# A change to a kernel

A Trainium2 kernel in Tile for eight cores. Each change is traced through the code before it is run; then its result is given, and at the end why.

## The inputs

From the reference program:

~~~python
D_MODEL = 2048
BATCH = 1
SEQ = 512
DEPTH = 1
HEAD_DIM = 128
ROPE_THETA = 10000.0
BLOCK = 128
A_PATTERNS = ((128, 1), (512, 4), (2048, 16))
A_HEADS_PER_GROUP = 4
A_GROUPS = len(A_PATTERNS)
A_HEADS = A_HEADS_PER_GROUP * A_GROUPS
A_QKV = A_HEADS * HEAD_DIM
A_OUT = A_HEADS_PER_GROUP * HEAD_DIM
B_Q_HEADS = 8
B_KV_HEADS = 2
B_GROUP = B_Q_HEADS // B_KV_HEADS
B_WINDOW = 128
B_Q = B_Q_HEADS * HEAD_DIM
B_KV = B_KV_HEADS * HEAD_DIM
IN_COLS = 3 * A_QKV + B_Q + 2 * B_KV + 2 * D_MODEL
PEER_HEADS = 8
PEER_QDIM = 256
PEER_HALF = PEER_QDIM // 2
N_KEYS = 128
N_EXPERTS = N_KEYS * N_KEYS
PEER_TOPK = 16
PEER_CHUNK = 128
PLE_DIM = 256
LN_EPS = 1e-5
DN_ALPHA = (2 * DEPTH) ** 0.25
DN_BETA = (8 * DEPTH) ** -0.25
kernel_name = "hybrid_dilated_swa_peer_deepnorm"
_drawn_inputs = setup_float32
def setup_float32(seed: int = 0) -> dict:
    key = jax.random.key(0)
    ks = jax.random.split(key, 18)
    f = jnp.float32
    def nrm(k, shape, scale):
        return jax.random.normal(k, shape, f) * scale
    return {
        "x": nrm(ks[0], (BATCH, SEQ, D_MODEL), 1.0),
        "p": nrm(ks[1], (DEPTH, BATCH, SEQ, PLE_DIM), 1.0),
        "w_in": nrm(ks[2], (DEPTH, D_MODEL, IN_COLS), D_MODEL ** -0.5),
        "sinks": nrm(ks[3], (DEPTH, B_Q_HEADS), 0.5),
        "w_branch_a": nrm(ks[4], (DEPTH, A_OUT, D_MODEL), A_OUT ** -0.5),
        "w_branch_b": nrm(ks[5], (DEPTH, B_Q, D_MODEL), B_Q ** -0.5),
        "w_out": nrm(ks[6], (DEPTH, D_MODEL, D_MODEL), DN_BETA * D_MODEL ** -0.5),
        "ln1_g": 1.0 + nrm(ks[7], (DEPTH, D_MODEL), 0.02),
        "ln1_b": nrm(ks[8], (DEPTH, D_MODEL), 0.02),
        "peer_wq": nrm(ks[9], (DEPTH, D_MODEL, PEER_HEADS * PEER_QDIM), D_MODEL ** -0.5),
        "peer_subkeys": nrm(ks[10], (DEPTH, PEER_HEADS, 2, N_KEYS, PEER_HALF), PEER_HALF ** -0.5),
        "peer_u": nrm(ks[11], (DEPTH, N_EXPERTS, D_MODEL), D_MODEL ** -0.5),
        "peer_v": nrm(ks[12], (DEPTH, N_EXPERTS, D_MODEL), DN_BETA * PEER_HEADS ** -0.5),
        "ple_gate": nrm(ks[13], (DEPTH, D_MODEL, D_MODEL), D_MODEL ** -0.5),
        "ple_proj": nrm(ks[14], (DEPTH, PLE_DIM, D_MODEL), DN_BETA * PLE_DIM ** -0.5),
        "ln2_g": 1.0 + nrm(ks[15], (DEPTH, D_MODEL), 0.02),
        "ln2_b": nrm(ks[16], (DEPTH, D_MODEL), 0.02),
    }
def setup_float32(seed=0):
    import zlib
    import numpy as np
    out = dict(_drawn_inputs(seed))
    spreads = {}
    factors = {'sinks': 8.0, 'ln2_g': 2.748, 'ln2_b': 2.901}
    for name, (base, spread) in spreads.items():
        noise = np.random.default_rng([zlib.crc32(name.encode()), seed]).standard_normal(out[name].shape)
        drawn = base * np.exp(spread * noise) if base else spread * noise
        out[name] = __import__('jax').numpy.asarray(drawn.astype(out[name].dtype))
    for name, factor in factors.items():
        out[name] = (out[name] * factor).astype(out[name].dtype)
    return out
def setup_inputs():
    return {k: jnp.asarray(v).astype(jnp.bfloat16) for k, v in setup_float32(0).items()}
~~~

## The kernel

This version passes the check below. Parts that the changes do not touch are left out, as marked.

~~~python
import numpy as np
import concourse.bass as bass
import concourse.tile as tile
from concourse import mybir
from concourse.kernels.custom_comms import mesh
BF = mybir.dt.bfloat16
F32 = mybir.dt.float32
U32 = mybir.dt.uint32
ALU = mybir.AluOpType
ACTF = mybir.ActivationFunctionType
AX = mybir.AxisListType
RG = [list(range(8))]
ALPHA = float(2.0 ** 0.25)
SCALE = float(128.0 ** -0.5)
NEG = -1e30
ALL = ("core_a", "core_b", "hbm")
def input_shard_spec():
    return {
        "sinks": (None, ALL),
        "w_branch_a": (None, None, ALL),
        "w_branch_b": (None, None, ALL),
        "w_out": (None, ALL, None),
# ... lines 23 to 29 left out
def _tables():
# ... lines 31 to 39 left out
    ma = np.zeros((2, 128, 1408), np.float32)
    for p in range(2):
        def g0(rel):
            d = (2 * i + p)[:, None] - (128 * rel + 2 * (blk % 64) + np.where(blk < 64, p, 1 - p))[None, :]
            return (d >= 0) & (d <= 128)
# ... lines 45 to 48 left out
        ma[p] = np.where(np.concatenate(ok, 1), 0.0, NEG)
    dq = off[:, None] - off[None, :]
    mb = np.where(np.concatenate([(dq + 128 >= 0) & (dq + 128 <= 127), (dq >= 0)], 1), 0.0, NEG)
# ... lines 52 to 54 left out
    iota = np.tile(np.arange(128, dtype=np.float32)[None, :], (128, 1))
    return rope, ma, mb.astype(np.float32), np.concatenate([ident, swap, ones, iota], 1)
def kernel(tc, ins, outs):
# ... lines 58 to 62 left out
    rope_d = nc.inline_tensor(rope_np.astype(bf), name="rope_tab")
    ma_d = nc.inline_tensor(ma_np.astype(bf), name="mask_a")
    mb_d = nc.inline_tensor(mb_np.astype(bf), name="mask_b")
    c_d = nc.inline_tensor(c_np.astype(bf), name="consts")
    pid = nc.partition_id()
    par = pid % 2
    slot = pid // 2
    kvh = pid // 4
    x_d = ins["x"][0]
    w_d = ins["w_in"][0]
    with ExitStack() as es:
        cst = es.enter_context(tc.tile_pool(name="cst", bufs=1))
        blk = es.enter_context(tc.tile_pool(name="blk", bufs=19))
        b8 = es.enter_context(tc.tile_pool(name="b8", bufs=6))
        wk = es.enter_context(tc.tile_pool(name="wk", bufs=2))
        ps = es.enter_context(tc.tile_pool(name="ps", bufs=2, space=bass.MemoryType.PSUM))
        flip = [0]
        def evac(out, in_, scale=None, act=False):
            flip[0] += 1
            if act or flip[0] % 2:
                if scale is None:
                    nc.scalar.copy(out, in_)
                else:
                    nc.scalar.mul(out, in_, scale)
            else:
                if scale is None:
                    nc.vector.tensor_copy(out, in_)
                else:
                    nc.vector.tensor_scalar(out, in_, scale, None, ALU.mult)
        def mm():
            return ps.tile([128, 512], F32, name="mm", tag="mm", bufs=4)
        def aux():
            return ps.tile([128, 512], F32, name="aux", tag="aux", bufs=2)
        def auxt():
            return ps.tile([128, 8, 128], BF, name="auxt", tag="aux", bufs=2)
        def utr():
            return ps.tile([128, 8, 128], BF, name="utr", tag="utr", bufs=2)
        def b4(shape, dt, name):
            return blk.tile(shape, dt, name=name, tag="blk")
        def t8(shape, dt, name):
            return b8.tile(shape, dt, name=name, tag="b8")
        def sm2(shape, dt, name):
            return wk.tile(shape, dt, name=name, tag="t2", bufs=6)
        def a2a(out, in_):
            mesh.tile_mesh_alltoall_device(tc, out, in_, replica_groups=RG)
        def ag(out, in_):
            mesh.tile_mesh_allgather_device(tc, out, in_, "R p f -> S p R f", replica_groups=RG)
        with tc.manual_schedule(engines={mybir.EngineType.PE}):
            clock = [0.0]
            later = []
            def after(delay, cost, fn):
                later.append((clock[0] + delay, len(later), cost, fn))
            def due(limit):
                while True:
                    ready = [e for e in later if e is not None and e[0] <= limit]
                    if not ready:
                        return
                    e = min(ready, key=lambda z: (z[0], z[1]))
                    later[e[1]] = None
                    clock[0] = max(clock[0], e[0]) + e[2]
                    e[3]()
            def pe(cost, fn, arrive=0.0):
                due(max(clock[0], arrive))
                clock[0] = max(clock[0], arrive)
                fn()
                clock[0] += cost
            fillers = []
            def hold(dst, src):
                nc.vector.tensor_copy(dst, src)
            def fill():
                while any(e is not None for e in later):
                    nxt = min(e[0] for e in later if e is not None)
                    if nxt <= clock[0] or not fillers:
                        due(max(nxt, clock[0]))
                    else:
                        cost, fn = fillers.pop(0)
                        fn()
                        clock[0] += cost
            cc = cst.tile([128, 512], BF, name="cc")
# ... lines 142 to 144 left out
            for tb in range(4):
                t = b4([128, 2048], BF, "xr")
                nc.sync.dma_start(out=t[:], in_=x_d[tb * 128:(tb + 1) * 128, :])
                xr.append(t)
            wqd = []
            v = w_d[:, bass.ds(pid * 512, 512)].rearrange("(k p) c -> p k c", p=128)
            for h in range(4):
                t = b4([128, 4, 512], BF, "wqd")
                nc.sync.dma_start(out=t[:], in_=v[:, h * 4:(h + 1) * 4, :])
                wqd.append(t)
            def load_mat(col):
                t = b4([128, 16, 128], BF, "wm")
                nc.sync.dma_start(out=t[:], in_=w_d[:, bass.ds(col, 128)].rearrange("(k p) c -> p k c", p=128))
                return t
            w_sn = load_mat(4096 + pid * 128 + kvh * 1024)
            w_qB = load_mat(4608 + pid * 128)
            def load_pair(dram, src=None):
                res = []
                v = dram.rearrange("(k p) c -> p k c", p=128)
                for h in range(2):
                    t = b4([128, 8, 256], BF, "wpair")
                    if src is not None:
                        hold(t[0:1, 0, 0:1], src)
                    nc.sync.dma_start(out=t[:], in_=v[:, h * 8:(h + 1) * 8, :])
                    res.append(t)
                return lambda k, c: res[k // 8][:, k % 8, c * 128:(c + 1) * 128]
            gw = [load_pair(w_d[:, bass.ds(6144 + n * 2048 + pid * 256, 256)]) for n in range(2)]
            xT = [t8([128, 8, 512], BF, "xT") for _ in range(2)]
            def x_block(tb):
                for h in range(2):
                    t = utr()
                    for k in range(8):
                        nc.tensor.transpose(t[:, k, :], xr[tb][:, (h * 8 + k) * 128:(h * 8 + k + 1) * 128], ident)
                    ov = xT[h][:].rearrange("p k (a m) -> p k a m", a=2)[:, :, :, tb * 64:(tb + 1) * 64]
                    evac(ov, t[:].rearrange("p k (m a) -> p k a m", a=2))
            for tb in range(4):
                pe(1.1, lambda tb=tb: x_block(tb), 4.5 + 1.7 * tb)
            rp = b4([128, 2, 1024], BF, "rp")
            hold(rp[0:1, :, 0:1024:256], xT[0][0:1, 0:2, 192:196])
            nc.scalar.dma_start(out=rp[:, :, 0:512], in_=rope_d[:, :, :].rearrange("a p t -> p a t"))
            nc.scalar.dma_start(out=rp[:, :, 512:768], in_=rope_d[:, :, bass.ds(par * 256, 256)].rearrange("a p t -> p a t"))
            nc.scalar.dma_start(out=rp[:, :, 768:1024], in_=rope_d[:, :, bass.ds(256 - par * 256, 256)].rearrange("a p t -> p a t"))
            mb = cst.tile([128, 256], BF, name="mb")
            nc.scalar.dma_start(out=mb[:], in_=mb_d[:, :])
            snk_b = cst.tile([128, 1], BF, name="snk_b")
            nc.scalar.dma_start(out=snk_b[:], in_=ins["sinks"][0:1, :].to_broadcast([128, 1]))
            ma = b4([128, 1408], BF, "ma")
            hold(ma[0:1, 0:1], xT[0][0:1, 0, 192:193])
            nc.scalar.dma_start(out=ma[:], in_=ma_d[bass.ds(par, 1), :, :].rearrange("a p t -> p (a t)"))
            snk = cst.tile([128, 2], F32, name="snk")
            nc.vector.tensor_scalar(snk[:, 0:1], snk_b[:], 1.0 / SCALE, None, ALU.mult)
            nc.vector.tensor_copy(snk[:, 1:2], snk_b[:])
            xm = cst.tile([128, 16, 64], BF, name="xm")
            for h in range(2):
                nc.vector.tensor_copy(xm[:, h * 8:(h + 1) * 8, :], xT[h][:, :, bass.ds(pid * 64, 64)])
            iot = cst.tile([128, 128, 8], BF, name="iot")
            nc.vector.tensor_copy(iot[:], iota.unsqueeze(2).to_broadcast([128, 128, 8]))
            iota8 = iot[:]
            def xall(k):
                return xT[k // 8][:, k % 8, :]
            uts, urs = [], []
            def u_fetch(src=None):
                if len(urs) < 16:
                    ec = len(urs)
                    ur = wk.tile([128, 2048], BF, name="ur", tag="ur", bufs=3)
                    if src is not None:
                        hold(ur[0:1, 0:1], src)
                    nc.sync.dma_start(out=ur[:], in_=ins["peer_u"][0][ec * 128:(ec + 1) * 128, :])
                    urs.append(ur)
            def u_load(act=False):
                ec = len(uts)
                ut = b4([128, 16, 128], BF, "ut")
                uts.append(ut)
                for h in range(2):
                    t = utr()
                    for k in range(8):
                        nc.tensor.transpose(t[:, k, :], urs[ec][:, (h * 8 + k) * 128:(h * 8 + k + 1) * 128], ident)
                    evac(ut[:, h * 8:(h + 1) * 8, :], t[:], act=act)
                u_fetch()
            wo, wbr = [], []
            lnr = cst.tile([64, 128], BF, name="lnr")
            def late_loads(src):
# ... lines 227 to 240 left out
                for _ in range(3):
                    u_fetch(src)
            zs = t8([128, 8, 512], BF, "zs")
            zr = t8([128, 8, 512], BF, "zr")
            zsn = cst.tile([128, 512], BF, name="zsn")
            zrn = t8([128, 8, 512], BF, "zrn")
            def quad(j):
                q = mm()
                for k in range(16):
                    nc.tensor.matmul(q[:], wqd[k // 4][:, k % 4, j * 128:(j + 1) * 128], xall(k), start=k == 0, stop=k == 15)
                nc.scalar.copy(zs[:, 2 * j, :], q[:])
                nc.vector.tensor_copy(zs[:, 2 * j + 1, 0:256], q[:, 256:512])
                nc.vector.tensor_copy(zs[:, 2 * j + 1, 256:512], q[:, 0:256])
            def single(w, dst):
                q = mm()
                for k in range(16):
                    nc.tensor.matmul(q[:], w[:, k, :], xall(k), start=k == 0, stop=k == 15)
                nc.scalar.copy(dst, q[:])
            zq = cst.tile([128, 512], BF, name="zq")
            for j in range(4):
                pe(4.2, lambda j=j: quad(j), 11.0 + 2.0 * j)
            a2a(zr[:], zs[:])
            pe(4.2, lambda: single(w_sn, zsn[:]), 19.0)
            ag(zrn[:], zsn[:])
            pe(4.2, lambda: single(w_qB, zq[:]), 22.0)
            def blocks(ap):
                return ap.rearrange("p (b a m) -> p a b m", b=4, a=2)
            def halves(ap):
                return ap.rearrange("p (a b m) -> p a b m", a=2, b=4)
            def roped(src, tab, dst, in_blocks):
                n, w = src.shape[1], src.shape[2]
                a = wk.tile([128, 2, 768], BF, name="ra", tag="ra")
# ... lines 273 to 275 left out
                def second():
                    for c0 in range(0, n * w, 512):
                        m = min(512, n * w - c0)
                        r = aux()
                        nc.tensor.matmul(r[:, 0:m], ident, a[:, 0, c0:c0 + m], start=True, stop=False)
                        nc.tensor.matmul(r[:, 0:m], swap, a[:, 1, c0:c0 + m], start=False, stop=True)
                        if in_blocks:
                            nc.scalar.copy(blocks(dst), halves(r[:]))
                        else:
                            nc.scalar.copy(dst[:, c0:c0 + m], r[:, 0:m])
                after(1.3, n * w * 0.001, second)
            def tokens_major(src, n, o):
                t = auxt()
                for b in range(n):
                    nc.tensor.transpose(t[:, b, :], src[:, b * 128:(b + 1) * 128], ident)
                nc.scalar.copy(o[:], t[:, 0:n, :])
            tab_t, tab_o, tab_ox = rp[:, :, 0:512], rp[:, :, 512:768], rp[:, :, 512:1024]
            qB = cst.tile([128, 512], BF, name="qB")
            kB = cst.tile([128, 512], BF, name="kB")
            vB = cst.tile([128, 4, 128], BF, name="vB")
            qAt = cst.tile([128, 768], BF, name="qAt")
            kA0 = cst.tile([128, 512], BF, name="kA0")
            kA12 = cst.tile([128, 512], BF, name="kA12")
            vA0 = cst.tile([128, 4, 128], BF, name="vA0")
            vA1 = cst.tile([128, 2, 128], BF, name="vA1")
            vA2 = cst.tile([128, 2, 128], BF, name="vA2")
            zf = zrn[:].rearrange("p r t -> p (r t)")
            def consume_a():
                roped(zr[:, 3:4, :], tab_ox, kA0[:], True)
                roped(zr[:, 0:3, 0:256], tab_o, qAt[:], False)
                roped(zr[:, 4:6, 0:256], tab_o, kA12[:], False)
                late_loads(zr[0:1, 0, 0:1])
                v_ = sm2([128, 512], BF, "v_")
                nc.vector.tensor_copy(blocks(v_[:]), halves(zr[:, 6, :]))
                after(1.5, 0.3, lambda: tokens_major(v_[:], 4, vA0))
                after(0.5, 0.15, lambda: tokens_major(zr[:, 7, 0:256], 2, vA1))
            def consume_b():
                roped(zq[:].unsqueeze(1), tab_t, qB[:], True)
                kz = sm2([128, 512], BF, "kz")
# ... lines 315 to 324 left out
            def nat(t, b):
                return t[:, b * 128:(b + 1) * 128]
            def attend(kind, pieces, mask, init, dst, done=None):
                n = len(pieces)
                w = n * 128
                sm = wk.tile([128, 896], F32, name="sm", tag="w4", bufs=3)
                mx = wk.tile([128, 5], F32, name="mx", tag="mx", bufs=6)
                for c0 in range(0, n, 4):
                    s = mm()
                    m1 = min(n, c0 + 4)
                    for m in range(c0, m1):
                        nc.tensor.matmul(s[:, (m - c0) * 128:(m - c0 + 1) * 128], pieces[m][0], pieces[m][1], start=True, stop=True)
                    last = m1 == n
                    sl = slice(c0 * 128, m1 * 128)
                    nc.vector.tensor_tensor_reduce(sm[:, sl], s[:, 0:(m1 - c0) * 128], mask[:, sl], 1.0, init if c0 == 0 else mx[:, 4:5],
                                                   ALU.add, ALU.max, mx[:, 0:1] if last else mx[:, 4:5])
                nc.vector.tensor_scalar(mx[:, 1:2], mx[:, 0:1], -SCALE, None, ALU.mult)
                pb = sm2([128, 896], BF, "pb")
                nc.scalar.activation(pb[:, 0:w], sm[:, 0:w], ACTF.Exp, bias=mx[:, 1:2], scale=SCALE, accum_out=mx[:, 2:3])
                if kind == "b":
                    nc.scalar.activation(mx[:, 3:4], snk[:, 1:2], ACTF.Exp, bias=mx[:, 1:2])
                    nc.vector.tensor_tensor(mx[:, 2:3], mx[:, 2:3], mx[:, 3:4], ALU.add)
                nc.vector.reciprocal(mx[:, 2:3], mx[:, 2:3])
                def second():
                    t = auxt()
                    for m in range(n):
                        nc.tensor.transpose(t[:, m, :], pb[:, m * 128:(m + 1) * 128], ident)
                    pt = sm2([128, 7, 128], BF, "pt")
                    evac(pt[:, 0:n, :], t[:, 0:n, :])
                    def third():
                        o = aux()
                        for m in range(n):
                            nc.tensor.matmul(o[:, 0:128], pt[:, m, :], pieces[m][2], start=m == 0, stop=m == n - 1)
                        ob = wk.tile([128, 128], BF, name="ob", tag="ob", bufs=3)
                        nc.vector.tensor_scalar(ob[:], o[:, 0:128], mx[:, 2:3], None, ALU.mult)
                        def fourth():
                            t2 = auxt()
                            nc.tensor.transpose(t2[:, 0, :], ob[:], ident)
                            nc.scalar.copy(dst, t2[:, 0, :] if kind == "a" else t2[:, 0, :].rearrange("p (a m) -> p a m", a=2))
                            if done is not None:
                                done()
                        after(0.6 + n * 0.07, 0.07, fourth)
                    after(0.6 + n * 0.18, n * 0.07, third)
                after(1.2 + n * 0.35, n * 0.07, second)
            osA = cst.tile([128, 256], BF, name="osA")
            osB = cst.tile([128, 512], BF, name="osB")
            orA = b4([128, 8, 256], BF, "orA")
            orB = t8([128, 8, 512], BF, "orB")
            ob_v = osB[:].rearrange("p (a m) -> p a m", a=2)
            def attend_b(b):
                pcs = [(nat(qB, b), nat(kB, kb), vB[:, kb, :]) for kb in ((b - 1, b) if b else (0,))]
                attend("b", pcs, mb[:, (0 if b else 128):256], snk[:, 0:1], ob_v[:, :, b * 64:(b + 1) * 64],
                       (lambda: (ag(orB[:], osB[:]), after(4.0, 0.0, lambda: None))) if b == 3 else None)
            def attend_a(u):
                sl = slice(u * 128, (u + 1) * 128)
                pcs = [(qAt[:, sl], nat(kA0, kb), vA0[:, kb, :]) for kb in ((1, 2, 3) if u else (0, 1))]
                for g in (1, 2):
                    for kb in range(u + 1):
                        qo, ko = g * 256, (g - 1) * 256
                        pcs.append((qAt[:, qo + u * 128:qo + (u + 1) * 128], kA12[:, ko + kb * 128:ko + (kb + 1) * 128], (vA1 if g == 1 else vA2)[:, kb, :]))
                attend("a", pcs, ma[:, 512:1408] if u else ma[:, 0:512], -3e38, osA[:, sl],
                       (lambda: ag(orA[:], osA[:])) if u else None)
            after(1.0, 0.0, consume_a)
            after(3.5, 0.0, consume_b)
            after(7.5, 0.4, lambda: attend_a(0))
            after(9.8, 0.4, lambda: attend_b(0))
            after(11.0, 0.6, lambda: attend_a(1))
            after(13.2, 0.2, lambda: attend_b(1))
            after(15.2, 0.2, lambda: attend_b(2))
            after(17.2, 0.2, lambda: attend_b(3))
            sg = b4([128, 4, 512], BF, "sg")
            def gate(n, c):
                q = mm()
                st = [0]
                def part():
                    for k in range(st[0], st[0] + 4):
                        nc.tensor.matmul(q[:], gw[n](k, c), xall(k), start=k == 0, stop=k == 15)
                    st[0] += 4
                    if st[0] == 16:
                        nc.scalar.activation(sg[:, n * 2 + c, :], q[:], ACTF.Tanh, scale=0.5)
                return part
# ... lines 406 to 411 left out
            sk = wk.tile([128, 2, 128], BF, name="sk", tag="m1")
            nc.sync.dma_start(out=sk[:], in_=ins["peer_subkeys"][0][0].rearrange("c n d -> n c d"))
            pr = wk.tile([128, 4, 256], BF, name="pr", tag="w4", bufs=3)
            nc.sync.dma_start(out=pr[:], in_=ins["p"][0][0].rearrange("(b t) c -> t b c", t=128))
            lnp = cst.tile([128, 4, 16], F32, name="lnp")
            skT = cst.tile([128, 2, 128], BF, name="skT")
            pT = cst.tile([128, 2, 512], BF, name="pT")
            def tables():
                t = utr()
                nc.tensor.transpose(t[:, 0, 0:64], lnr[:], ident[0:64, 0:64])
                nc.vector.tensor_copy(lnp[:], t[:, 0, 0:64].rearrange("p (n c) -> p n c", n=4))
                t = utr()
                for c in range(2):
                    nc.tensor.transpose(t[:, c, :], sk[:, c, :], ident)
                nc.scalar.copy(skT[:], t[:, 0:2, :])
            def p_table():
                t = utr()
                for tb in range(4):
                    for h in range(2):
                        nc.tensor.transpose(t[:, h * 4 + tb, :], pr[:, tb, h * 128:(h + 1) * 128], ident)
                for c in range(2):
                    for a in range(2):
                        nc.vector.tensor_copy(pT[:, c, :].rearrange("p (h a r t) -> p a r h t", h=2, a=2, r=4)[:, a],
                                              t[:, c * 4:(c + 1) * 4, :].rearrange("p r (h t a) -> p a r h t", h=2, a=2)[:, a])
            fillers.append((0.3, tables))
            fillers.append((0.6, p_table))
            for _ in range(12):
                fillers.append((1.1, u_load))
            def layer_norm(y, n, gi, dst, cont):
                cat = wk.tile([128, 16, 2, n], BF, name="cat", tag="cat", bufs=1)
                nc.vector.tensor_copy(cat[:, :, 0, :], y)
                nc.scalar.activation(cat[:, :, 1, :], y, ACTF.Square)
                def stats():
                    st = aux()
                    for c in range(16):
                        nc.tensor.matmul(st[:, 0:2 * n], ones, cat[:, c, :, :], start=c == 0, stop=c == 15)
                    mv = wk.tile([128, 3, n], F32, name="mv", tag="mv")
                    nc.vector.tensor_copy(mv[:, 0:2, :], st[:, 0:2 * n].rearrange("p (a t) -> p a t", a=2))
                    nc.vector.tensor_tensor(mv[:, 2, :], mv[:, 0, :], mv[:, 0, :], ALU.mult)
                    nc.vector.scalar_tensor_tensor(mv[:, 1, :], mv[:, 1, :], 1e-5, mv[:, 2, :], ALU.add, ALU.subtract)
                    nc.scalar.activation(mv[:, 1, :], mv[:, 1, :], ACTF.Sqrt)
                    nc.vector.reciprocal(mv[:, 1, :], mv[:, 1, :])
                    shp = [128, 16, n]
                    nc.vector.tensor_tensor(y, y, mv[:, 0:1, :].to_broadcast(shp), ALU.subtract)
                    nc.vector.tensor_tensor(y, y, mv[:, 1:2, :].to_broadcast(shp), ALU.mult)
                    nc.vector.tensor_tensor(y, y, lnp[:, gi, :].unsqueeze(2).to_broadcast(shp), ALU.mult)
                    nc.vector.tensor_tensor(dst, y, lnp[:, gi + 1, :].unsqueeze(2).to_broadcast(shp), ALU.add)
                    after(1.5 + 0.08 * n, 0.0, cont)
                after(0.5 + 0.04 * n, 0.55, stats)
            h1f = cst.tile([128, 16, 64], F32, name="h1f")
            hT = [None, None]
            oA = orA[:].rearrange("p (j a) (r t) -> p j (a r) t", j=4, r=4)
            sgv = sg[:].rearrange("p n (r t) -> p n r t", r=8)
            def branch(h, c, mg):
                hs = slice(h * 32, (h + 1) * 32)
                y = mm()
                for i in range(8):
                    nc.tensor.matmul(y[:, 256:512], wbr[1][:, i, c * 128:(c + 1) * 128],
                                     orB[:, i, :].rearrange("p (r t) -> p r t", r=8)[:, :, hs], start=i == 0, stop=i == 7)
                for j in range(4):
                    nc.tensor.matmul(y[:, 0:256], wbr[0][:, j, c * 128:(c + 1) * 128], oA[:, j, :, hs], start=j == 0, stop=j == 3)
                m1 = wk.tile([128, 2, 256], BF, name="m1", tag="m1")
                for a in range(2):
                    nc.vector.scalar_tensor_tensor(m1[:, a, :].rearrange("p (r t) -> p r t", r=8), sgv[:, a * 2 + c, :, hs], 1.0,
                                                   y[:, a * 256:(a + 1) * 256].rearrange("p (r t) -> p r t", r=8), ALU.add, ALU.mult)
                nc.vector.tensor_tensor(mg[:, c, :], m1[:, 0, :], m1[:, 1, :], ALU.add)
            def w_out_part(c2, mg, ms):
                q = mm()
                for ci in range(2):
                    c = c2 * 2 + ci
                    for k in range(2):
                        nc.tensor.matmul(q[:, ci * 256:(ci + 1) * 256], wo[k][:, c * 128:(c + 1) * 128], mg[:, k, :], start=k == 0, stop=k == 1)
                evac(ms[:, :, c2 * 2:c2 * 2 + 2, :], q[:].rearrange("p (c s t) -> p s c t", c=2, s=8), 0.5)
            def mixed(h, mr):
# ... lines 486 to 491 left out
                h1s = wk.tile([128, 16, 32], BF, name="h1s", tag="h1s", bufs=1)
                def cont():
                    hT[h] = t8([128, 8, 512], BF, "hT")
                    ag(hT[h][:], h1s[:].rearrange("p c t -> p (c t)"))
                    nc.vector.tensor_tensor(y, y, lnp[:, 1, :].unsqueeze(2).to_broadcast([128, 16, 32]), ALU.add)
                    after(5.2, 4.2, lambda: queries(h))
                layer_norm(y, 32, 0, h1s[:], cont)
            def hk(h, k):
                return hT[h][:, :, k * 32:(k + 1) * 32]
            tv = cst.tile([128, 4, 2, 16], F32, name="tv")
            ti = cst.tile([128, 4, 2, 16], U32, name="ti")
            bv = cst.tile([128, 4, 16], F32, name="bv")
            bi = cst.tile([128, 4, 16], U32, name="bi")
            gs = cst.tile([128, 4, 2], F32, name="gs")
            pk = cst.tile([128, 4, 3, 16], BF, name="pk")
            ksend = cst.tile([16, 3, 512], BF, name="ksend")
            iota16 = iota8[:, 0:16, 0]
            gr = [None, None]
            def top16(vals, idx, src, scratch):
                nc.vector.max(vals[:, 0:8], src)
                nc.vector.max_index(idx[:, 0:8], vals[:, 0:8], src)
                nc.vector.match_replace(scratch, vals[:, 0:8], src, -3e38)
                nc.vector.max(vals[:, 8:16], scratch)
                nc.vector.max_index(idx[:, 8:16], vals[:, 8:16], scratch)
            def queries(h):
                qT = sm2([128, 2, 256], BF, "qT")
                q = mm()
                for c in range(2):
                    for k in range(16):
                        nc.tensor.matmul(q[:, c * 256:(c + 1) * 256], wq(k, c), hk(h, k), start=k == 0, stop=k == 15)
                nc.scalar.copy(qT[:], q[:].rearrange("p (c t) -> p c t", c=2))
                after(4.2 + 1.0, 0.3, lambda: scores(h, qT))
            def scores(h, qT):
# ... lines 525 to 542 left out
                ge = wk.tile([128, 2, 16], F32, name="ge", tag="ge")
# ... lines 544 to 548 left out
                tif = wk.tile([128, 2, 2, 16], F32, name="tif", tag="tif")
                nc.vector.tensor_copy(tif[:], ti[:, hb])
                ab = wk.tile([128, 2, 32], U32, name="ab", tag="ab")
                abf = wk.tile([128, 2, 32], F32, name="abf", tag="abf")
# ... lines 553 to 556 left out
                eq = wk.tile([128, 2, 32, 16], F32, name="eq", tag="w4", bufs=3)
                for c in range(2):
# ... lines 559 to 562 left out
                    idf = wk.tile([128, 32], F32, name="idf", tag="idf")
# ... lines 564 to 566 left out
            def pack(h):
                t = auxt()
                for tl in range(2):
                    for c in range(3):
                        nc.tensor.transpose(t[0:16, c * 2 + tl, :], pk[:, h * 2 + tl, c, :], ident)
                nc.vector.tensor_copy(ksend[:, :, h * 256:(h + 1) * 256], t[0:16, 0:6, :].rearrange("p (c b) t -> p c (b t)", c=3))
                kr = wk.tile([128, 3, 32], BF, name="kr", tag="kr")
                mesh.tile_mesh_alltoall_device(tc, kr[:], ksend[:, :, h * 256:(h + 1) * 256], "R k c (S t) -> S (R k) c t", replica_groups=RG)
                gsd = t8([128, 8, 16, 32], BF, "gsd")
                for t0 in range(0, 32, 8):
                    after((20.0 if h == 0 else 14.0) + t0 * 0.3, 0.6, lambda t0=t0: one_hot(h, t0, kr, gsd))
            def one_hot(h, t0, kr, gsd):
                oh = wk.tile([128, 2, 128, 8], BF, name="oh", tag="w4", bufs=3)
                for c in range(2):
                    nc.vector.tensor_tensor(oh[:, c], kr[:, c:c + 1, t0:t0 + 8].to_broadcast([128, 128, 8]), iota8, ALU.is_equal)
                nc.vector.tensor_tensor(oh[:, 0], oh[:, 0], kr[:, 2:3, t0:t0 + 8].to_broadcast([128, 128, 8]), ALU.mult)
                for e in range(2):
                    q = aux()
                    for i in range(4):
                        nc.tensor.matmul(q[:, i * 128:(i + 1) * 128], oh[:, 1, :, e * 4 + i], oh[:, 0, :, e * 4 + i], start=True, stop=True)
                    a = t0 + e * 4
                    evac(act=True, out=gsd[:].rearrange("p s l t -> p (s l) t")[:, :, a:a + 4], in_=q[:].rearrange("p (t i) -> p i t", t=4))
                if t0 == 24:
                    g = t8([128, 8, 16, 32], BF, "gr")
                    a2a(g[:].rearrange("p s l t -> p s (l t)"), gsd[:].rearrange("p s l t -> p s (l t)"))
                    gr[h] = g
                    for fn in on_gate[h]:
                        fn()
            def embed(c, pls):
                q = mm()
                for h in range(2):
                    for k in range(16):
                        nc.tensor.matmul(q[:, h * 256:(h + 1) * 256], pg(k, c), hk(h, k), start=k == 0, stop=k == 15)
                th = sm2([128, 512], BF, "th")
                nc.scalar.activation(th[:], q[:], ACTF.Tanh, scale=0.5)
                r = aux()
                for k in range(2):
                    nc.tensor.matmul(r[:], pj[:, k, c * 128:(c + 1) * 128], pT[:, k, :], start=k == 0, stop=k == 1)
                for h in range(2):
                    hc = slice(h * 256, (h + 1) * 256)
                    nc.vector.scalar_tensor_tensor(pls[h][:, :, c, :], th[:, hc].rearrange("p (s t) -> p s t", s=8), 1.0,
                                                   r[:, hc].rearrange("p (s t) -> p s t", s=8), ALU.add, ALU.mult)
            def embed_add(h, pls):
                plr = sm2([128, 8, 64], BF, "plr")
                a2a(plr[:], pls[h][:].rearrange("p s c t -> p s (c t)"))
                v = h1f[:, :, h * 32:(h + 1) * 32]
                nc.vector.scalar_tensor_tensor(v, v, 2.0 * ALPHA, plr[:].rearrange("p s (c t) -> p (s c) t", c=2), ALU.mult, ALU.add)
            on_gate = [[], []]
            gls = []
            def weigh(h, ec, gl):
                gv = gr[h][:, :, ec, :]
                nc.vector.tensor_tensor(gv, gv, gl[:, h * 256:(h + 1) * 256].rearrange("p (r t) -> p r t", r=8), ALU.mult)
            def expert(ec):
                q = mm()
                for h in range(2):
                    for k in range(16):
                        nc.tensor.matmul(q[:, h * 256:(h + 1) * 256], uts[ec][:, k, :], hk(h, k), start=k == 0, stop=k == 15)
                if ec % 4 == 0:
                    gls.append(b4([128, 4, 512], BF, "gl"))
                gl = gls[-1][:, ec % 4, :]
                nc.scalar.activation(gl, q[:], ACTF.Gelu)
                for h in range(2):
                    if gr[h] is None:
                        on_gate[h].append(lambda h=h: weigh(h, ec, gl))
                    else:
                        weigh(h, ec, gl)
            for h in range(2):
                mg = wk.tile([128, 2, 256], BF, name="mg", tag="mg")
# ... lines 635 to 637 left out
                    fill()
                for c in range(2):
                    pe(1.6, lambda c=c: branch(h, c, mg))
                pe(1.1, fillers.pop(0)[1])
                for c2 in range(8):
                    pe(0.55, lambda c2=c2: w_out_part(c2, mg, ms))
                a2a(mr[:], ms[:].rearrange("p s c t -> p s (c t)"))
                after(5.2, 2.1, lambda h=h, mr=mr: mixed(h, mr))
            pj = cst.tile([128, 2, 256], BF, name="pj")
            nc.sync.dma_start(out=pj[:], in_=ins["ple_proj"][0].rearrange("(k p) c -> p k c", p=128))
            pg = load_pair(ins["ple_gate"][0], mg[0:1, 0, 0:1])
            while hT[1] is None:
                nxt = min(e[0] for e in later if e is not None)
                if fillers and nxt > clock[0]:
                    cost, fn = fillers.pop(0)
                    fn()
                    clock[0] += cost
                else:
                    due(max(nxt, clock[0]))
            hready = clock[0] + 5.0
            while fillers:
                cost, fn = fillers.pop(0)
                pe(cost, fn)
            pls = [wk.tile([128, 8, 2, 32], BF, name="pls", tag="m1") for _ in range(2)]
            due(max(hready, clock[0]))
            for c in range(2):
                pe(4.8, lambda c=c: embed(c, pls), hready)
            for h in range(2):
                embed_add(h, pls)
            vt = []
            def v_fetch():
                ec = len(vt)
                if ec < 16:
                    t = b4([128, 2048], BF, "vt")
                    nc.sync.dma_start(out=t[:], in_=ins["peer_v"][0][ec * 128:(ec + 1) * 128, :])
                    vt.append(t)
            for ec in range(16):
                if len(uts) < 16:
                    pe(1.1, lambda: u_load(True))
                else:
                    v_fetch()
                pe(4.2, lambda ec=ec: expert(ec))
            while len(vt) < 16:
                v_fetch()
            o_v = outs[0][0].rearrange("(r4 b i a) d -> b a r4 i d", r4=4, b=4, i=16, a=2)
            def v_part(b, c4, snd):
                bs = slice((b % 2) * 16, (b % 2) * 16 + 16)
                q = mm()
                for ci in range(4):
                    c = c4 * 4 + ci
                    for ec in range(16):
                        nc.tensor.matmul(q[:, ci * 128:(ci + 1) * 128], vt[ec][:, c * 128:(c + 1) * 128],
                                         gr[b // 2][:, :, ec, bs], start=ec == 0, stop=ec == 15)
                evac(snd[:, :, c4 * 4:(c4 + 1) * 4, :], q[:].rearrange("p (c s i) -> p s c i", c=4, s=8))
            def finish_block(b, rcv):
                q = aux()
                for r in range(8):
                    nc.tensor.matmul(q[:, 0:256], ident, rcv[:, r, :], start=r == 0, stop=r == 7)
                y2 = wk.tile([128, 16, 16], F32, name="y2", tag="mg")
                nc.vector.scalar_tensor_tensor(y2[:], h1f[:, :, b * 16:(b + 1) * 16], 0.5, q[:, 0:256].rearrange("p (c i) -> p c i", c=16), ALU.mult, ALU.add)
                h2 = wk.tile([128, 16, 16], BF, name="h2", tag="h2")
                def cont():
                    fr = wk.tile([128, 8, 256], BF, name="fr", tag="w4", bufs=3)
                    ag(fr[:], h2[:].rearrange("p i c -> p (i c)"))
                    after(3.6, 1.1, lambda: write_block(b, fr))
                layer_norm(y2[:], 16, 2, h2[:].rearrange("p i c -> p c i"), cont)
            def write_block(b, fr):
                frv = fr[:].rearrange("p r (i c) -> p (r i) c", c=16)
                fo = wk.tile([128, 2048], BF, name="fo", tag="w4", bufs=3)
                for h in range(2):
                    t = utr()
                    for c in range(8):
                        nc.tensor.transpose(t[:, c, :], frv[:, :, h * 8 + c], ident)
                    evac(fo[:, h * 1024:(h + 1) * 1024], t[:].rearrange("p c d -> p (c d)"))
                nc.sync.dma_start(out=o_v[b, 0], in_=fo[0:64, :])
                nc.scalar.dma_start(out=o_v[b, 1], in_=fo[64:128, :])
            for b in range(4):
                snd = wk.tile([128, 8, 16, 16], BF, name="snd", tag="w4", bufs=3)
                for c4 in range(4):
                    pe(4.25, lambda c4=c4: v_part(b, c4, snd))
                rcv = wk.tile([128, 8, 256], BF, name="rcv", tag="w4", bufs=3)
# ... lines 719 to 722 left out
~~~

## The check

Each version is built for the chip and then run in the instruction-level simulator with its race detector on. The run must end, and the outputs must be finite and agree with the reference within bounds. A version can fail by a data race, a semaphore race, a deadlock, NaN or inf, wrong values, a read of memory that it has not written, or a refusal by the build. The simulator fills memory that was never written with NaN and refuses most reads of bytes that still belong to an earlier tile. Tile gives a tile its slot at its first write; tiles of one tag take their slots in the order in which the code first writes them, while other ready work may be reordered; a deadlock over slots is found when the kernel is built.

## Change 1, to the kernel above

~~~diff
--- before.py
+++ after.py
@@ -103,10 +103,14 @@
             return b8.tile(shape, dt, name=name, tag="b8")
         def sm2(shape, dt, name):
             return wk.tile(shape, dt, name=name, tag="t2", bufs=6)
-        def a2a(out, in_):
-            mesh.tile_mesh_alltoall_device(tc, out, in_, replica_groups=RG)
+        turn = [0]
+        def stream():
+            turn[0] += 1
+            return f"s{turn[0] % 4}"
+        def a2a(out, in_, pattern=None):
+            mesh.tile_mesh_alltoall_device(tc, out, in_, pattern, replica_groups=RG, stream=stream())
         def ag(out, in_):
-            mesh.tile_mesh_allgather_device(tc, out, in_, "R p f -> S p R f", replica_groups=RG)
+            mesh.tile_mesh_allgather_device(tc, out, in_, "R p f -> S p R f", replica_groups=RG, stream=stream())
         with tc.manual_schedule(engines={mybir.EngineType.PE}):
             clock = [0.0]
             later = []
@@ -146,18 +150,10 @@
                 t = b4([128, 2048], BF, "xr")
                 nc.sync.dma_start(out=t[:], in_=x_d[tb * 128:(tb + 1) * 128, :])
                 xr.append(t)
-            wqd = []
-            v = w_d[:, bass.ds(pid * 512, 512)].rearrange("(k p) c -> p k c", p=128)
-            for h in range(4):
-                t = b4([128, 4, 512], BF, "wqd")
-                nc.sync.dma_start(out=t[:], in_=v[:, h * 4:(h + 1) * 4, :])
-                wqd.append(t)
             def load_mat(col):
                 t = b4([128, 16, 128], BF, "wm")
                 nc.sync.dma_start(out=t[:], in_=w_d[:, bass.ds(col, 128)].rearrange("(k p) c -> p k c", p=128))
                 return t
-            w_sn = load_mat(4096 + pid * 128 + kvh * 1024)
-            w_qB = load_mat(4608 + pid * 128)
             def load_pair(dram, src=None):
                 res = []
                 v = dram.rearrange("(k p) c -> p k c", p=128)
@@ -168,32 +164,38 @@
                     nc.sync.dma_start(out=t[:], in_=v[:, h * 8:(h + 1) * 8, :])
                     res.append(t)
                 return lambda k, c: res[k // 8][:, k % 8, c * 128:(c + 1) * 128]
+            w_sn = load_mat(4096 + pid * 128 + kvh * 1024)
+            rp = b4([128, 2, 1024], BF, "rp")
+            nc.sync.dma_start(out=rp[:, :, 0:512], in_=rope_d[:, :, :].rearrange("a p t -> p a t"))
+            nc.sync.dma_start(out=rp[:, :, 512:768], in_=rope_d[:, :, bass.ds(par * 256, 256)].rearrange("a p t -> p a t"))
+            nc.sync.dma_start(out=rp[:, :, 768:1024], in_=rope_d[:, :, bass.ds(256 - par * 256, 256)].rearrange("a p t -> p a t"))
+            w_qB = load_mat(4608 + pid * 128)
+            wqd = []
+            v = w_d[:, bass.ds(pid * 512, 512)].rearrange("(k p) c -> p k c", p=128)
+            for h in range(4):
+                t = b4([128, 4, 512], BF, "wqd")
+                nc.sync.dma_start(out=t[:], in_=v[:, h * 4:(h + 1) * 4, :])
+                wqd.append(t)
+            mb = cst.tile([128, 256], BF, name="mb")
+            nc.sync.dma_start(out=mb[:], in_=mb_d[:, :])
+            snk_b = cst.tile([128, 1], BF, name="snk_b")
+            nc.sync.dma_start(out=snk_b[:], in_=ins["sinks"][0:1, :].to_broadcast([128, 1]))
+            ma = b4([128, 1408], BF, "ma")
+            nc.sync.dma_start(out=ma[:], in_=ma_d[bass.ds(par, 1), :, :].rearrange("a p t -> p (a t)"))
+            snk = cst.tile([128, 2], F32, name="snk")
+            nc.vector.tensor_scalar(snk[:, 0:1], snk_b[:], 1.0 / SCALE, None, ALU.mult)
+            nc.vector.tensor_copy(snk[:, 1:2], snk_b[:])
             gw = [load_pair(w_d[:, bass.ds(6144 + n * 2048 + pid * 256, 256)]) for n in range(2)]
             xT = [t8([128, 8, 512], BF, "xT") for _ in range(2)]
             def x_block(tb):
                 for h in range(2):
-                    t = utr()
+                    t = utr() if h else auxt()
                     for k in range(8):
                         nc.tensor.transpose(t[:, k, :], xr[tb][:, (h * 8 + k) * 128:(h * 8 + k + 1) * 128], ident)
                     ov = xT[h][:].rearrange("p k (a m) -> p k a m", a=2)[:, :, :, tb * 64:(tb + 1) * 64]
                     evac(ov, t[:].rearrange("p k (m a) -> p k a m", a=2))
             for tb in range(4):
                 pe(1.1, lambda tb=tb: x_block(tb), 4.5 + 1.7 * tb)
-            rp = b4([128, 2, 1024], BF, "rp")
-            hold(rp[0:1, :, 0:1024:256], xT[0][0:1, 0:2, 192:196])
-            nc.scalar.dma_start(out=rp[:, :, 0:512], in_=rope_d[:, :, :].rearrange("a p t -> p a t"))
-            nc.scalar.dma_start(out=rp[:, :, 512:768], in_=rope_d[:, :, bass.ds(par * 256, 256)].rearrange("a p t -> p a t"))
-            nc.scalar.dma_start(out=rp[:, :, 768:1024], in_=rope_d[:, :, bass.ds(256 - par * 256, 256)].rearrange("a p t -> p a t"))
-            mb = cst.tile([128, 256], BF, name="mb")
-            nc.scalar.dma_start(out=mb[:], in_=mb_d[:, :])
-            snk_b = cst.tile([128, 1], BF, name="snk_b")
-            nc.scalar.dma_start(out=snk_b[:], in_=ins["sinks"][0:1, :].to_broadcast([128, 1]))
-            ma = b4([128, 1408], BF, "ma")
-            hold(ma[0:1, 0:1], xT[0][0:1, 0, 192:193])
-            nc.scalar.dma_start(out=ma[:], in_=ma_d[bass.ds(par, 1), :, :].rearrange("a p t -> p (a t)"))
-            snk = cst.tile([128, 2], F32, name="snk")
-            nc.vector.tensor_scalar(snk[:, 0:1], snk_b[:], 1.0 / SCALE, None, ALU.mult)
-            nc.vector.tensor_copy(snk[:, 1:2], snk_b[:])
             xm = cst.tile([128, 16, 64], BF, name="xm")
             for h in range(2):
                 nc.vector.tensor_copy(xm[:, h * 8:(h + 1) * 8, :], xT[h][:, :, bass.ds(pid * 64, 64)])
@@ -244,10 +246,15 @@
             zr = t8([128, 8, 512], BF, "zr")
             zsn = cst.tile([128, 512], BF, name="zsn")
             zrn = t8([128, 8, 512], BF, "zrn")
-            def quad(j):
-                q = mm()
-                for k in range(16):
+            quads = {}
+            def quad(j, part):
+                if part == 0:
+                    quads[j] = mm()
+                q = quads[j]
+                for k in range(part * 4, part * 4 + 4):
                     nc.tensor.matmul(q[:], wqd[k // 4][:, k % 4, j * 128:(j + 1) * 128], xall(k), start=k == 0, stop=k == 15)
+                if part < 3:
+                    return
                 nc.scalar.copy(zs[:, 2 * j, :], q[:])
                 nc.vector.tensor_copy(zs[:, 2 * j + 1, 0:256], q[:, 256:512])
                 nc.vector.tensor_copy(zs[:, 2 * j + 1, 256:512], q[:, 0:256])
@@ -257,12 +264,9 @@
                     nc.tensor.matmul(q[:], w[:, k, :], xall(k), start=k == 0, stop=k == 15)
                 nc.scalar.copy(dst, q[:])
             zq = cst.tile([128, 512], BF, name="zq")
-            for j in range(4):
-                pe(4.2, lambda j=j: quad(j), 11.0 + 2.0 * j)
-            a2a(zr[:], zs[:])
-            pe(4.2, lambda: single(w_sn, zsn[:]), 19.0)
+            pe(4.2, lambda: single(w_sn, zsn[:]), 13.0)
             ag(zrn[:], zsn[:])
-            pe(4.2, lambda: single(w_qB, zq[:]), 22.0)
+            pe(4.2, lambda: single(w_qB, zq[:]), 17.2)
             def blocks(ap):
                 return ap.rearrange("p (b a m) -> p a b m", b=4, a=2)
             def halves(ap):
@@ -374,7 +378,7 @@
             def attend_b(b):
                 pcs = [(nat(qB, b), nat(kB, kb), vB[:, kb, :]) for kb in ((b - 1, b) if b else (0,))]
                 attend("b", pcs, mb[:, (0 if b else 128):256], snk[:, 0:1], ob_v[:, :, b * 64:(b + 1) * 64],
-                       (lambda: (ag(orB[:], osB[:]), after(4.0, 0.0, lambda: None))) if b == 3 else None)
+                       (lambda: ag(orB[:], osB[:])) if b == 3 else None)
             def attend_a(u):
                 sl = slice(u * 128, (u + 1) * 128)
                 pcs = [(qAt[:, sl], nat(kA0, kb), vA0[:, kb, :]) for kb in ((1, 2, 3) if u else (0, 1))]
@@ -383,15 +387,17 @@
                         qo, ko = g * 256, (g - 1) * 256
                         pcs.append((qAt[:, qo + u * 128:qo + (u + 1) * 128], kA12[:, ko + kb * 128:ko + (kb + 1) * 128], (vA1 if g == 1 else vA2)[:, kb, :]))
                 attend("a", pcs, ma[:, 512:1408] if u else ma[:, 0:512], -3e38, osA[:, sl],
-                       (lambda: ag(orA[:], osA[:])) if u else None)
-            after(1.0, 0.0, consume_a)
-            after(3.5, 0.0, consume_b)
-            after(7.5, 0.4, lambda: attend_a(0))
-            after(9.8, 0.4, lambda: attend_b(0))
-            after(11.0, 0.6, lambda: attend_a(1))
-            after(13.2, 0.2, lambda: attend_b(1))
-            after(15.2, 0.2, lambda: attend_b(2))
-            after(17.2, 0.2, lambda: attend_b(3))
+                       (lambda: (ag(orA[:], osA[:]), after(3.0, 0.0, lambda: None))) if u == 0 else None)
+            after(0.0, 0.0, consume_b)
+            for b in range(4):
+                after(4.5 + 2.2 * b, 0.3, lambda b=b: attend_b(b))
+            for j in range(4):
+                for part in range(4):
+                    pe(1.05, lambda j=j, part=part: quad(j, part))
+            a2a(zr[:], zs[:])
+            after(4.2, 0.0, consume_a)
+            after(7.0, 0.4, lambda: attend_a(1))
+            after(8.2, 0.4, lambda: attend_a(0))
             sg = b4([128, 4, 512], BF, "sg")
             def gate(n, c):
                 q = mm()
@@ -436,7 +442,7 @@
             fillers.append((0.3, tables))
             fillers.append((0.6, p_table))
             for _ in range(12):
-                fillers.append((1.1, u_load))
+                fillers.append((1.9, u_load))
             def layer_norm(y, n, gi, dst, cont):
                 cat = wk.tile([128, 16, 2, n], BF, name="cat", tag="cat", bufs=1)
                 nc.vector.tensor_copy(cat[:, :, 0, :], y)
@@ -571,10 +577,10 @@
                         nc.tensor.transpose(t[0:16, c * 2 + tl, :], pk[:, h * 2 + tl, c, :], ident)
                 nc.vector.tensor_copy(ksend[:, :, h * 256:(h + 1) * 256], t[0:16, 0:6, :].rearrange("p (c b) t -> p c (b t)", c=3))
                 kr = wk.tile([128, 3, 32], BF, name="kr", tag="kr")
-                mesh.tile_mesh_alltoall_device(tc, kr[:], ksend[:, :, h * 256:(h + 1) * 256], "R k c (S t) -> S (R k) c t", replica_groups=RG)
+                a2a(kr[:], ksend[:, :, h * 256:(h + 1) * 256], "R k c (S t) -> S (R k) c t")
                 gsd = t8([128, 8, 16, 32], BF, "gsd")
                 for t0 in range(0, 32, 8):
-                    after((20.0 if h == 0 else 14.0) + t0 * 0.3, 0.6, lambda t0=t0: one_hot(h, t0, kr, gsd))
+                    after((30.0 if h == 0 else 16.0) + t0 * 0.3, 0.6, lambda t0=t0: one_hot(h, t0, kr, gsd))
             def one_hot(h, t0, kr, gsd):
                 oh = wk.tile([128, 2, 128, 8], BF, name="oh", tag="w4", bufs=3)
                 for c in range(2):
@@ -638,7 +644,8 @@
                     fill()
                 for c in range(2):
                     pe(1.6, lambda c=c: branch(h, c, mg))
-                pe(1.1, fillers.pop(0)[1])
+                if h == 0:
+                    pe(0.3, lambda: None)
                 for c2 in range(8):
                     pe(0.55, lambda c2=c2: w_out_part(c2, mg, ms))
                 a2a(mr[:], ms[:].rearrange("p s c t -> p s (c t)"))
~~~

### Trace

1. The hunks, in diff order.
 - `a2a` and `ag` gain `stream=stream()`, a rotation over four names; `a2a` gains `pattern`.
 - In tag `blk`, `w_sn`, `rp`, `w_qB`, `wqd` and `ma` are loaded in a new order before `gw`, on `nc.sync`; two `hold` lines go. `mb` and `snk_b` (pool `cst`) move too.
 - `x_block` takes `auxt()` (tag `aux`) for h = 0.
 - `quad` splits into four parts of four matmuls and keeps its `mm` bank in `quads`.
 - The two `single` projections move ahead of the quads.
 - `attend_b` drops its idle entry. The `ag` of `osA` into `orA` moves from u = 1 to u = 0, and the start times of `attend_a` and `attend_b` change.
 - `u_load` filler cost becomes 1.9; the `pack` exchange goes through `a2a`; `one_hot` delays grow; the forced `fillers.pop` in the h loop goes.

2. Loads. `blk` has 19 slots. Before: 4 xr, 4 wqd, w_sn, w_qB, 4 gw, rp, ma = 16. After: 4 xr, w_sn, rp, w_qB, 4 wqd, ma, 4 gw = 16. Does removing the `hold` lines leave a tile unwritten? The three DMAs into `rp` cover columns 0:512, 512:768 and 768:1024; `ma` is written whole by its DMA. The removed copies only delayed those loads. `snk` reads `snk_b` after its DMA in the code, so Tile orders the pair. Nothing is lost here.

3. `x_block`. `auxt()` is [128, 8, 128] BF, 2 KiB per partition, one bank, as is `utr()`. Each tile gets eight transposes of 128 even-length columns, then one `evac`. Tag `aux` has two slots, and each evacuation depends only on transposes already issued. That closes the bank question.

4. `quad`. For j = 0, part 0 calls `mm()` and runs k = 0..3 with `start` at k = 0; part 1 runs 4..7; part 3 ends at k = 15 with `stop`, then copies out. Between parts, `due` may run `attend_b` work, which takes another `mm` slot. Tag `mm` has four slots and one quad is open at a time, each attend tile being read by a reduction soon after. Two live tiles never share a bank, so the accumulation is not disturbed. `zs` is complete before `a2a(zr[:], zs[:])`: j = 0..3 write planes 0..7.

5. Streams. The names are s1, s2, s3, s0 in turn. Whether the mesh helper needs ordering across streams is not shown, and the Trainium skill does not say. Passing `None` as the pattern replaces an omitted argument; the helper's default is not visible either. Neither point supports a fault.

6. `osA`. It is one `cst` tile of 256 columns. `attend_a(0)` writes 0:128 and `attend_a(1)` writes 128:256, each in its `fourth`. The gather of all 256 columns is now called from the `done` of u = 0. Starting u = 1 first suggests it also ends first. Does it? The delays depend on `n`: u = 0 has 2 + 2 = 4 pieces, u = 1 has 3 + 4 = 7.
 - u = 0: 1.2 + 1.40 = 2.60 to `second`, 0.6 + 0.72 = 1.32 to `third`, 0.6 + 0.28 = 0.88 to `fourth`. Sum 4.80.
 - u = 1: 3.65, 1.86, 1.09. Sum 6.60.
 The later start is 1.2 units behind, while its chain is 1.8 shorter. Stage costs and filler steps decide the rest, so they are run next.

7. Run as `fill` would run it, clock 0 just after `a2a`. The attend_b chains are short (entry for b = 3 at 11.1 from its base, against sixteen parts of 1.05) and are taken as finished. The gate lines are left out; their parts are taken as fillers, and a quarter of a 4.2 projection is taken as 1.05.
 - Four fillers reach 4.2. `consume_a` runs and queues three `roped` seconds at 5.5 (0.512, 0.768, 0.512) and token transposes at 5.7 (0.3) and 4.7 (0.15).
 - Filler to 5.25; the 4.7 entry makes 5.40. Filler to 6.45; the others make 8.542.
 - Both attends (7.0 and 8.2) are now overdue. `attend_a(1)`: clock 8.942, `second` at 12.592. `attend_a(0)`: clock 9.342, `second` at 11.942.
 - Fillers to 12.492. `second` of u = 0: clock 12.772, `third` at 14.092. `second` of u = 1: clock 13.262, `third` at 15.122.
 - Filler to 14.312. `third` of u = 0: clock 14.592, `fourth` at 15.472.
 - Filler to 15.642. `third` of u = 1 (15.122): clock 16.132, `fourth` at 17.222. Then `fourth` of u = 0 (15.472) runs and calls `ag(orA[:], osA[:])`.
 The gather is emitted while columns 128:256 have no writer in the code yet.

8. Does another rounding save it? If the 4.2 comparison just misses, `consume_a` runs at 5.25 and the seconds fall at 6.55. The clock passes through 9.592 with both attends overdue again: `second` at 13.642 for u = 1 and 12.992 for u = 0, so u = 0 still leads. With no fillers in the attend chains and starts exactly at 7.0 and 8.2, `fourth` falls near 14.3 for u = 0 and 15.0 for u = 1. A filler boundary falling between the two `second` entries could reverse the order, so the left-out gate cost leaves some doubt.

9. What follows from that order. Tile derives the dependency from the access history: the gather waits for the u = 0 copy, and the later u = 1 copy is ordered behind the gather's read. Nothing makes the gather wait for a write not yet traced. `osA` is a `cst` tile with `bufs=1`, written nowhere else, so half of each partition row is never-written memory, NaN in the simulator, and `branch` would carry it through `oA`.

10. Remaining places. `fillers.pop` removal: `while fillers` still drains all twelve `u_load` entries before `expert`, which adds the last four. The `one_hot` delays move that callback's work later. The moved `attend_b` work reads `mb`, `snk` and `qB`, written earlier in the code; `consume_b` is left out in part. `orB` is gathered in the `done` of b = 3, whose equal-length chain starts 2.2 after that of b = 2. These close.

11. Weighing. The one fault found is the gather of `osA` ahead of its second half, fixed by emission order and so not dependent on engine timing. The forecast is a read of never-written memory, with NaN as its visible effect; the doubt is the unseen gate cost.

Verdict before the run: it reads memory that it has not written, or goes out of bounds (chance of passing: 17 in 100).

### Result

The version read memory that it had not written, or went out of bounds.

~~~text
concourse.bass_interp.WorkerFailure: Worker process crashed during simulation: 1 (exit code 1), 2 (exit code 1), 3 (exit code 1), 4 (exit code 1), 5 (exit code 1), 6 (exit code 1), 7 (exit code 1), 8 (exit code 1)
Worker 1 raised RuntimeError: Attempt to read data for sbuf tensor osA_306 (id: 45) accessed memory that's partially uninitialized
(The other workers' errors are in this exception's `raised`, and on stderr.)
~~~

## Trying a fix

Steps 7 and 9 found this fault: the partially uninitialized `osA_306` of Worker 1's message is `osA`, gathered from the `done` of u = 0 before columns 128:256 are written. The gather must follow whichever half ends last. The removed `fillers.pop` also leaves fillers unguaranteed before `branch`.

~~~diff
--- before.py
+++ after.py
@@ -380,4 +380,10 @@
                 attend("b", pcs, mb[:, (0 if b else 128):256], snk[:, 0:1], ob_v[:, :, b * 64:(b + 1) * 64],
                        (lambda: ag(orB[:], osB[:])) if b == 3 else None)
+            ended_a = []
+            def done_a(u):
+                ended_a.append(u)
+                if len(ended_a) == 2:
+                    ag(orA[:], osA[:])
+                    after(3.0, 0.0, lambda: None)
             def attend_a(u):
                 sl = slice(u * 128, (u + 1) * 128)
@@ -388,5 +394,5 @@
                         pcs.append((qAt[:, qo + u * 128:qo + (u + 1) * 128], kA12[:, ko + kb * 128:ko + (kb + 1) * 128], (vA1 if g == 1 else vA2)[:, kb, :]))
                 attend("a", pcs, ma[:, 512:1408] if u else ma[:, 0:512], -3e38, osA[:, sl],
-                       (lambda: (ag(orA[:], osA[:]), after(3.0, 0.0, lambda: None))) if u == 0 else None)
+                       lambda: done_a(u))
             after(0.0, 0.0, consume_b)
             for b in range(4):
@@ -643,4 +649,7 @@
                 if h == 0:
                     fill()
+                    while len(fillers) > 13:
+                        cost, fn = fillers.pop(0)
+                        pe(cost, fn)
                 for c in range(2):
                     pe(1.6, lambda c=c: branch(h, c, mg))
~~~

Either finishing order now traces both `osA` writes before the gather. `tables` may remain after `fill`, and layer norm needs `lnp`. Draining to 13 entries, `p_table` plus twelve `u_load`, supplies `lnp`. No tile is added. The unseen risk lies in the left-out lines, the slot order of `blk` and `w4`, and the new streams. Chance of passing: 77 in 100.

The patched version passed the check.

The run confirms that the patched version passes; it was not run on a chip. `done_a` cures the fault in either finishing order and gives up nothing of the change. The drain to 13 entries was not tested alone, so its need is unproven. "The removed `fillers.pop` also leaves fillers unguaranteed before `branch`" is false: that pop stood after both `branch` calls of its h, so it ran no filler ahead of the first reads of `sg`.

## Why change 1 failed

The rule comes from the code and the run: Tile orders a read only behind writes already traced, so a gather of a whole tile has to be traced after the last write to it. Before the change the gather hung on u = 1, which started 3.5 later (11.0 against 7.5) and had the longer chain.

A chip would be harmed: the u = 1 copy is ordered behind the gather's read, so stale bytes would go to every core (not run).

The trace in hindsight. The forecast was right. Step 6 put the chain lengths against the starts, and step 7 ran the clock; its order for the two `fourth` entries, 15.472 against 17.222, holds. Step 9 is right that the unwritten half holds NaN in the simulator, but "`branch` would carry it through `oA`" and step 11, "with NaN as its visible effect", are false: the run stopped with an error at the read of `osA` itself. Step 7 rested on gate parts from left-out lines, guessed to be fillers of 1.05 each; the result bears out the order it gave, not that guess. Step 5 left the stream rotation and the `None` pattern open; the patched version keeps both and passed the check.

To carry over. When a collective over a whole tile is issued from one of several delayed completion callbacks, add each chain's own delays, which here grow with `n`, and the costs run in between to its start, rather than compare start times alone. Check that the callback issuing it is traced after every write to the tile.
